# A change to a kernel

A Trainium2 kernel in raw Bass for eight cores. Each change is traced through the code before it is run; then its result is given, and at the end why.

## The inputs

From the reference program:

~~~python
D_MODEL = 2048
BATCH = 4
SEQ = 2048
DEPTH = 1
GRID_W = 64
CTX_LEN = 256
HEAD_DIM = 128
N_Q_HEADS = 12
N_KV_HEADS = 4
Q_PER_KV = N_Q_HEADS // N_KV_HEADS
N_FOURIER_GROUPS = 4
FOURIER_GROUP_DIM = 128
ATTN_WIDTH = N_Q_HEADS * HEAD_DIM
KV_WIDTH = N_KV_HEADS * HEAD_DIM
FOURIER_WIDTH = N_FOURIER_GROUPS * FOURIER_GROUP_DIM
IN_WIDTH = ATTN_WIDTH + 2 * KV_WIDTH + FOURIER_WIDTH
MIX_WIDTH = ATTN_WIDTH + FOURIER_WIDTH
D_FF = 4 * D_MODEL
Q_BLOCK = 128
ROPE_THETA = 10000.0
ROPE_AXIS_DIM = HEAD_DIM // 2
N_MOD = 6
EPS = 1e-6
kernel_name = "hybrid_gqa_fourier_dit_prefix_layer"
def setup_inputs(seed: int = 0) -> dict:
    key = jax.random.key(seed)
    ks = jax.random.split(key, 16)
    f32 = jnp.float32
    n = lambda k, shape, s: jax.random.normal(k, shape, f32) * s
    return {
        "x": n(ks[0], (BATCH, SEQ, D_MODEL), 1.0),
        "c": n(ks[1], (BATCH, D_MODEL), 1.0),
        "ctx": n(ks[2], (BATCH, CTX_LEN, D_MODEL), 1.0),
        "c_ctx": n(ks[3], (D_MODEL,), 1.0),
        "w_ada": n(ks[4], (DEPTH, D_MODEL, N_MOD * D_MODEL), D_MODEL ** -0.5),
        "b_ada": n(ks[5], (DEPTH, N_MOD * D_MODEL), 0.02),
        "norm1_g": 1.0 + n(ks[6], (DEPTH, D_MODEL), 0.02),
        "w_in": n(ks[7], (DEPTH, D_MODEL, IN_WIDTH), D_MODEL ** -0.5),
        "q_norm_g": 1.0 + n(ks[8], (DEPTH, HEAD_DIM), 0.02),
        "k_norm_g": 1.0 + n(ks[9], (DEPTH, HEAD_DIM), 0.02),
        "w_fourier": n(ks[10], (DEPTH, N_FOURIER_GROUPS, FOURIER_GROUP_DIM, FOURIER_GROUP_DIM), FOURIER_GROUP_DIM ** -0.5),
        "w_out": n(ks[11], (DEPTH, MIX_WIDTH, D_MODEL), MIX_WIDTH ** -0.5),
        "norm2_g": 1.0 + n(ks[12], (DEPTH, D_MODEL), 0.02),
        "w_mlp1": n(ks[13], (DEPTH, D_MODEL, D_FF), D_MODEL ** -0.5),
        "w_mlp2": n(ks[14], (DEPTH, D_FF, D_MODEL), D_FF ** -0.5),
        "final_norm_g": 1.0 + n(ks[15], (D_MODEL,), 0.02),
    }
~~~

## The kernel

This version passes the check below. Parts that the changes do not touch are left out, as marked.

~~~python
import heapq
from itertools import chain
import numpy as np
from contextlib import ExitStack
import concourse.bass as bass
import concourse.mybir as mybir
from concourse.bass_utils import run_bass_kernel_spmd
F32 = mybir.dt.float32
BF16 = mybir.dt.bfloat16
ALU = mybir.AluOpType
AF = mybir.ActivationFunctionType
AX = mybir.AxisListType
D = 2048
# ... lines 14 to 18 left out
EPS = 1e-6
# ... lines 20 to 22 left out
TAIL = {'pe': 0.164, 'act': 0.12, 'dve': 0.09, 'pool': 0.15, 'sp': 0.0}
# ... lines 24 to 27 left out
class Rec:
    def __init__(self, nc):
        self.nc = nc
        self.ops = []
        self.base = {}
        self.dma_cnt = {}
        self.level = 0.0
        self.lag = 0
    def buf(self, name, off, shape, dt=F32):
# ... lines 37 to 66 left out
    def add(self, eng, fn, reads=(), writes=(), dur=0.1, dma=None, nbytes=0, level=None, after=(), far=((), ())):
# ... lines 68 to 75 left out
        self.ops.append(dict(i=i, eng=eng, fn=fn, r=r, w=w, dur=dur, dma=dma, nbytes=nbytes, ev=ev, after=after,
                             prio=(self.level if level is None else level, i + self.lag)))
# ... lines 78 to 84 left out
    def mms(self, items, level=None, more=False):
        dur = 0.0
        for o, l, r, a, b in items:
            n = self.fs(r)
            c = max(n / 2.4 + 1.5, 26) / 1e3
            if r.dtype == F32:
                c *= 4
            if l.shape[1] == 32:
                c /= 4
            dur += c
        if items[0][1].shape[1] == 32:
            dur += 0.2
        def fn(e):
            for o, l, r, a, b in items:
                ins = e.matmul(o, lhsT=l, rhs=r, start=a, stop=b, skip_group_check=more)
            return ins
        self.add('pe', fn, [x for it in items for x in (it[1], it[2])], [it[0] for it in items], dur, level=level)
    def acc(self, out, pairs, step=4, level=None):
        n = len(pairs)
        for k in range(0, n, step):
            self.mms([(out, l, r, q == 0, q == n - 1) for q, (l, r) in list(enumerate(pairs))[k:k + step]], level)
    def trs(self, items, ident, level=None):
# ... lines 107 to 111 left out
    def act(self, out, in_, func, scale=1.0, bias=None, accum=None, level=None):
        kw = {}
        reads, writes = [in_], [out]
        dur = 0.051 + self.fs(in_) / 1.2e3
        if not isinstance(scale, float):
            reads.append(scale)
            dur += 0.108
        if bias is not None:
            kw['bias'] = bias
            if not isinstance(bias, float):
                reads.append(bias)
        if accum is not None:
            kw['accum_out'] = accum
            writes.append(accum)
            dur += 0.19
        self.add('act', lambda e: e.activation(out=out, in_=in_, func=func, scale=scale, **kw), reads, writes, dur, level=level)
    def tt(self, out, a, b, op, eng='dve', level=None):
        n = self.fs(out)
        if eng == 'dve':
            half = not self.inps(a, b) and all(x.dtype == BF16 for x in (out, a, b))
            dur = (n / (2 if half else 1) + 80 + 58 * self.inps(a, b)) / 960.
        else:
            dur = 0.25 + n * 1.85e-3
        self.add(eng, lambda e: e.tensor_tensor(out=out, in0=a, in1=b, op=op), [a, b], [out], dur, level=level)
    def stt(self, out, a, s, b, op0, op1, level=None):
        self.add('dve', lambda e: e.scalar_tensor_tensor(out=out, in0=a, scalar=s, in1=b, op0=op0, op1=op1),
                 [a, b] + ([] if isinstance(s, float) else [s]), [out], (self.fs(out) + 64 + 58 * self.inps(a, b)) / 960., level=level)
    def ts(self, out, a, s1, s2, op0, op1=None, level=None):
        kw = {} if op1 is None else dict(op1=op1)
        self.add('dve', lambda e: e.tensor_scalar(out=out, in0=a, scalar1=s1, scalar2=s2, op0=op0, **kw),
                 [a] + [s for s in (s1, s2) if s is not None and not isinstance(s, float)], [out],
                 (self.fs(out) / (1 if self.inps(a) else 2) + 64) / 960., level=level)
    def copy(self, out, in_, eng='dve', level=None):
        if eng == 'act':
            self.add('act', lambda e: e.copy(out=out, in_=in_), [in_], [out], 0.051 + self.fs(in_) / 1.2e3, level=level)
        else:
            self.add('dve', lambda e: e.tensor_copy(out=out, in_=in_), [in_], [out], (self.fs(out) + 50) / 960., level=level)
    def inps(self, *aps):
        return any(self.base[a.tensor.name][0] == 'P' for a in aps)
    def memset(self, out, v, eng='dve', level=None):
        self.add(eng, lambda e: e.memset(out, v), [], [out], 0.1, level=level)
    def dma(self, q, out, in_, key, load=True, level=None, after=(), far=((), ())):
        nb = 4 * 128 * (self.fs(out) if load else self.fs(in_))
        return self.add(q, lambda e: e.dma_start(out=out, in_=in_), [] if load else [in_], [out] if load else [],
                        0.55 if q == 'pool' else 0.45, dma=key, nbytes=nb, level=level, after=after, far=far)
    def graph(self):
# ... lines 158 to 162 left out
        index = {s: {c: k for k, c in enumerate(sorted(cuts[s]))} for s in cuts}
        lastw = {s: [None] * len(index[s]) for s in cuts}
        rd = {s: [[] for _ in index[s]] for s in cuts}
        for op in self.ops:
            i, eng, deps = op['i'], op['eng'], {}
# ... lines 168 to 219 left out
        for _ in range(PASSES):
# ... lines 221 to 230 left out
    def list_schedule(self, took):
# ... lines 232 to 251 left out
        while len(order) < len(ops):
# ... lines 253 to 263 left out
            while pend[e] and pend[e][0][0] <= t:
                _, p, i = heapq.heappop(pend[e])
# ... lines 266 to 270 left out
            done = free[e] + TAIL[e]
            if op['dma'] is not None:
                issued[e].append((free[e], i))
                done = free[e] + took[i]
            op['t1'] = done
            order.append(op)
            for q in succ[i]:
                if i not in ops[q]['pre']:
                    est[q] = max(est[q], free[e])
                else:
                    same = ops[q]['eng'] == e and op['dma'] is None
                    to = ops[q]['eng']
# ... lines 283 to 287 left out
    def plan(self):
# ... lines 289 to 296 left out
        for op in self.order:
            eng = op['eng']
# ... lines 299 to 328 left out
    def emit(self, stack):
# ... lines 330 to 334 left out
        dsem = {k: stack.enter_context(nc.semaphore('d_' + str(k))) for k in self.dma_cnt}
        per = {e: [o for o in self.order if o['eng'] == e] for e in ENGS}
        def run(name, eng):
            for op in per[name]:
                for kind, a, b, q in op['waits']:
                    if kind == 1:
                        eng.wait_ge(esem[a], self.sig[q])
                    else:
                        eng.wait_ge(dsem[a], b)
                ins = op['fn'](eng)
                if op['dma'] is not None:
                    ins.then_inc(dsem[op['dma']], 16)
                elif op['i'] in self.sig:
                    ins.then_inc(esem[name], 1)
            if name == 'sp':
                for k, v in self.dma_cnt.items():
                    if k.startswith('out'):
                        eng.wait_ge(dsem[k], v)
        with nc.Block() as block:
            @block.tensor
            def _(e):
                run('pe', e)
            @block.scalar
            def _(e):
                run('act', e)
            @block.vector
            def _(e):
                run('dve', e)
            @block.gpsimd
            def _(e):
                run('pool', e)
            @block.sync
            def _(e):
                run('sp', e)
ORDER = [8, 14, 10, 12, 9, 15, 11, 13, 0, 6, 2, 4, 1, 7, 3, 5, 16, 17]
KSEQ = [4, 5, 8, 7, 9, 6, 10, 0, 11, 1, 12, 2, 13, 3, 14, 15, 16, 17]
KORDER = [ORDER[n] for n in KSEQ if n < 16]
NPAIR = 32
GROUPS = [10, 9, 9, 4]
KH = max(GROUPS)
QUADS = (3, 0, 1, 2)
DORDER = [(0, 1, 2, 3, 4, 5, 6, 7), (7, 6, 1, 0, 3, 2, 5, 4), (0, 1, 2, 3, 4, 5, 6, 7)]
# ... lines 377 to 382 stand in the diff
        [(12, 4, 'pool', 2), (0, 4, 'dve', 4), (4, 4, 'dve', 4), (8, 4, 'dve', 4)],
        [(12, 4, 'pool', 2), (0, 4, 'dve', 4), (4, 4, 'dve', 4), (8, 4, 'dve', 4)]]
CB = {}
CF = {}
def _slots():
    o = 0
    for n, w in (('ident', 128), ('ones', 128), ('selb', 384), ('dft2', 16), ('rr2', 8)):
        CB[n] = (o, w)
        o += w
    CB['_'] = (o, 0)
# ... lines 393 to 396 left out
    CF['_'] = (o, 0)
_slots()
def build_program():
    nc = bass.Bass("TRN2", target_bir_lowering=False)
    R = Rec(nc)
    def din(name, shape, dt=F32):
        return nc.dram_tensor(name, list(shape), dt, kind="ExternalInput").ap()
    xt_d = din("xt", [18 * 128, 2048])
    xo_d = din("xo", [2 * 128, 16 * 512])
    wada_d = din("w_ada", [48 * 128, 16 * 256])
# ... lines 407 to 413 stand in the diff
    wf_d = din("w_f", [128, 512])
    cb_d = din("cb", [128, CB['_'][0]])
    cf_d = din("cf", [128, CF['_'][0]])
    ropek_d = din("rope_k", [8 * 128, 256])
    ropeq_d = din("rope_q", [128, 1024])
    ct_d = din("dft_c", [128, 4 * 512])
    st_d = din("dft_s", [128, 4 * 512])
    idf_d = din("ident", [128, 128])
    rr_d = din("dft_r", [1, 4 * 512])
    ccsc_d = din("dft_ch", [128, 256])
    mid_d = nc.dram_tensor("mid", [32 * 128, 512], F32, kind="Internal").ap()
    out_d = nc.dram_tensor("out", [2 * 16 * 128, 512], F32, kind="ExternalOutput").ap()
    with ExitStack() as st:
        slab_bytes = 207 * KB + 768
        st.enter_context(nc.sbuf_tensor("slab", [128, slab_bytes // 4], F32))
        R.sb0 = nc.sbuf_base - slab_bytes
        psum = [st.enter_context(nc.psum_tensor("ps_%d" % b, [128, 512], F32)) for b in range(8)]
        PS = [p[:, :] for p in psum]
        for b in range(8):
            R.base[PS[b].tensor.name] = ('P', b * 2048)
        PSB = [p[:, :].bitcast(BF16) for p in psum]
        o = [0]
        def small(name, shape, dt=F32):
            n = int(np.prod(shape)) * (2 if dt == BF16 else 4)
            b = R.buf(name, o[0], shape, dt)
            o[0] += -(-n // 32) * 32
            return b
        cb = small('cb', [CB['_'][0]], BF16)
        cf = small('cf', [CF['_'][0]])
        modcol = small('modcol', [6, 16, 2])
        gs = small('gs', [16, 2])
        gs2 = small('gs2', [16])
        stat = small('stat', [18, 6])
        qst = small('qst', [16, 12])
        rcol = small('rcol', [4, 2])
        buc = small('buc', [4])
# ... lines 450 to 455 stand in the diff
        SQA = small('sqa', [512])
        o_sqa = o[0] - 2 * KB
        assert o[0] <= 11.5 * KB, o[0]
        def cbv(n):
            return cb[:, CB[n][0]:CB[n][0] + CB[n][1]]
        def cfv(n):
            return cf[:, CF[n][0]:CF[n][0] + CF[n][1]]
        ident, ones = cbv('ident'), cbv('ones')
        dft2, rr2 = cbv('dft2'), cbv('rr2')
# ... lines 465 to 467 left out
        def at(name, kb, shape, dt=F32):
            return R.buf(name, int((kb - 0.5 if kb < 144 else kb) * KB), shape, dt)
        H = [at('h_%d' % i, 12 + 4 * i, [16, 128], BF16) for i in range(8)]
        WU = at('wu', 60, [16, 512], BF16)
        WV = at('wv', 76, [16, 512], BF16)
        WK = at('wk', 92, [16, 512], BF16)
# ... lines 474 to 476 left out
        HF = [at('hf_%d' % i, 52 + 4 * i, [16, 128], BF16) for i in range(2)]
        qT = [at('qT_%d' % i, kb, [4, 1024], BF16) for i, kb in enumerate((76, 92, 100))]
        mixF = at('mixF', 84, [4, 1024], BF16)
# ... lines 480 to 484 left out
        XS = [at('xs_%d' % i, kb, [16, 128]) for i, kb in enumerate((144, 152, 160, 192, 176, 184))]
        XI = [4, 1, 5, 2, 0, 3, 0, 1, 2, 3, 0, 1, 2, 3, 0, 1, 1, 0]
        SQ = [at('sqx_%d' % i, kb, [16, 128], BF16) for i, kb in enumerate((168, 200))]
        Y = [at('y_%d' % i, 176 + 2 * i, [512]) for i in range(4)]
        YL = Y + [at('yl_%d' % i, kb, [512]) for i, kb in enumerate((186, 190, 172, 174))]
        YK = [at('yk_%d' % i, kb, [512]) for i, kb in enumerate((168, 170, 174))]
# ... lines 491 to 495 left out
        BK, BKC, BVD = [at(n, 194 + 2 * i, [512]) for i, n in enumerate(('bk', 'bkc', 'bvd'))]
        BQ = [R.buf('bq_0', o_sqa, [512]), at('bq_1', 196, [512])]
        ROP = [at('rope_%d' % i, 200 + i, [2, 128]) for i in range(2)]
        RQ = [at('ropeq_%d' % i, 198 + 6 * i, [4, 128]) for i in range(2)]
        ROG = [at('ropeg_%d' % i, 202 + i, [256]) for i in range(2)]
        UA = at('ua', 204, [512])
        CT = at('dftc', 144, [4, 512], BF16)
        ST = at('dfts', 148, [4, 512], BF16)
        AB = [at('ab_%d' % i, 156 + i, [512], BF16) for i in range(4)]
        WCS = at('wcs', 204, [3, 4, 128], BF16)
        RR = at('rr', 152, [4, 512], BF16)
        WFT = at('wft', 156, [512])
# ... lines 508 to 514 stand in the diff
        H21 = [at('h2_1', 140, [4, 512], BF16), at('h2_2', 192, [12, 512], BF16)]
        SQN = [at('sqn_%d' % i, 204 + i, [512], BF16) for i in range(2)]
        SQB = at('sqb', 206, [512], BF16)
        TMP = [BV, cf[:, CF['qg'][0]:CF['qg'][0] + 512]]
        HSA = at('hs_a', 144, [8, 512], BF16)
        HS1 = at('hs_1', 152, [8, 512], BF16)
        HS2 = at('hs_2', 176, [8, 512], BF16)
        WC = [at('wc_%d' % i, 60 + 8 * i, [4, 8, 128], BF16) for i in range(2)]
        WRAW = [at('wr_%d' % i, 12 + 5 * i, [2, KH, 128], BF16) for i in range(4)]
        WSUM = [at('ws_%d' % i, 32 + 2.5 * i, [KH, 128], BF16) for i in range(4)]
        A2 = [at('a2_%d' % i, kb, [KH, 512], BF16) for i, kb in enumerate((76, 86, 96, 42, 108, 118, 128))]
        AL = at('al', 52, [8, 512], BF16)
        PL = [A2[c][:, KH - 1, :] for c in range(7)] + [AL[:, i, :] for i in range(8)] + [at('al_1', 188, [512], BF16)]
        PLS = [PL[7:11], PL[11:15], PL[0:4], PL[4:7] + PL[15:16]]
        TT = ([at('tt_%d' % i, kb, [512]) for i, kb in enumerate((106, 184, 186, 204))] + TMP + [SQA])
        W2L = [at('wl_%d' % i, kb, [n, 8, 128], BF16) for i, (kb, n) in enumerate(((140, 2), (200, 2), (138, 1), (12, 5), (108, 2), (76, 4)))]
        AR = [at('ar_%d' % i, (60 + 2 * i) if i < 8 else (36 + 2 * i), [512]) for i in range(12)]
        AF_ = {k: at('accf_%d' % i, kb, [4, 512]) for i, (k, kb) in enumerate((((0, 0), 60), ((1, 0), 68), ((0, 2), 144), ((1, 2), 152),
                                                                            ((0, 1), 160), ((0, 3), 168), ((1, 1), 176), ((1, 3), 192)))}
        TN = [at('tn_%d' % i, 96 + 2 * i, [512]) for i in range(2)]
        def ACCF(tg, d):
            return AF_[tg, d // 4][:, d % 4, :]
        def ACC(tg, d):
            return A1[:, d, :] if tg else A0[d // 8][:, d % 8, :]
        def H2(tg, k):
            if tg == 0:
                return H20[:, k, :]
            return H21[0][:, k, :] if k < 4 else H21[1][:, k - 4, :]
        def rows(t, i, n=128):
            return t[i * n:(i + 1) * n, :]
        cnt = {}
        def rot(name, n):
            cnt[name] = cnt.get(name, -1) + 1
            return cnt[name] % n
        R.level = 0
# ... lines 550 to 556 left out
        def ada(i, slots, key, dlevel, level, banks, after=(), parts=1):
# ... lines 558 to 580 left out
        def bias_rows(w, bank, level, br=BR):
# ... lines 582 to 586 left out
        def bias_bc(sel, bank, dst, br=BR):
# ... lines 588 to 593 left out
        def load_win(cbk, dst, key, level, after=()):
# ... lines 595 to 601 left out
        last = []
        for i in range(8):
            last = ada(8 + i, AD0, 'ada', 0.0, 0.0, [7, 6], last)
            if i % 2 == 0:
                last = load_quarter(WV, wv_d, i // 2, 'wv', 0.0, last)
        def evac(out, in_, which, n=2):
# ... lines 608 to 623 left out
        def qk(bank, y, rstd, bias, rope, g2, dst, late=False, slot=None, on_act=False):
# ... lines 625 to 656 left out
        def uprime(n):
            t = ORDER[n]
            R.level = 0.95
            s3, ha, hb, x, hf = stat[:, n, :], hs[n - 1], hs[n], XS[XI[n]], HF[n // 2 % 2]
# ... lines 661 to 680 left out
        NLATE = 8
        def vu(n):
# ... lines 683 to 688 left out
            sq = SQ[n % 2 if n < NLATE else 0]
# ... lines 690 to 692 left out
            s3 = stat[:, n, :]
# ... lines 694 to 736 left out
        last = load_win(3, WK, 'wk', 0.1, last)
        links = {n: keys[n]() for n in range(NF)}
        for q in range(4):
            last = load_quarter(WU, wu_d, q, 'wu', 0.1, last)
# ... lines 741 to 748 left out
        for i in range(8):
            last = ada(i, AD0[0:2], 'adz', 0.2, 0.5, [7, 6], last, 2)
# ... lines 751 to 764 left out
        R.level = 1.6
# ... lines 766 to 818 left out
        def q_block(cbk, pbanks, tbanks, tiles=range(8)):
            w = WQ[cbk % 2]
            bq = BQ[cbk % 2]
            if cbk:
                bias_rows(w, tbanks[rot('tq', len(tbanks))], R.level)
                bias_bc(selb[0], tbanks[rot('tq', len(tbanks))], bq)
            for t in tiles:
                h, rstd = hslot[t]
                b = pbanks[rot('pq', len(pbanks))]
                R.acc(PS[b], [(h[:, k, :], w[:, k, :]) for k in range(16)])
                yield qk(b, Y[rot('yd', 4)], rstd, bq, RQ[t // 4][:, t % 4, :], qg2, qT[cbk][:, :, t * 128:(t + 1) * 128])
        def load_rq(i):
            R.dma('sp', RQ[i].rearrange("p k n -> p (k n)"), ropeq_d[:, 512 * i:512 * (i + 1)], 'ropeq%d' % i)
        load_rq(0)
        load_rq(1)
        R.level = 1.8
        done = None
        for out in q_block(0, [0, 1, 2], [6, 7], range(4)):
            if done:
                done(6 + rot('tq', 2))
            done = out
        done(6 + rot('tq', 2))
        load_wq(1, 1.85)
        def side():
            q = chain(q_block(0, [6, 7], [7, 6], range(4, 8)), q_block(1, [6, 7], [7, 6]), q_block(2, [6, 7], [7, 6]))
            na, nq, done = 23, 0, None
            for u in range(24):
                while nq < 20 and nq < 2 + u:
                    if done:
                        done(6 + rot('tq', 2))
                    done = next(q)
                    nq += 1
                    if nq == 4:
                        load_wq(2, 1.95)
                if nq == 20 and done:
# ... lines 854 to 872 stand in the diff
            kv = hd // 3
            q = qT[hd // 4][:, hd % 4, qg * 512:(qg + 1) * 512]
            ob = [3 + rot('ob', 3) for _ in range(2)]
            for ci, ch in enumerate(ORDER):
                sb = rot('sb', 3)
                pt = PT[rot('pt', 7)]
                if ci in (4, 13):
# ... lines 880 to 885 stand in the diff
                R.lag = 0
                for f in range(2):
                    R.mms([(PS[ob[f]][:, i * 129:(i + 1) * 129], pt[:, (2 * f + i) * 128:(2 * f + i + 1) * 128], V[:, ci, kv, 0:129],
                            ci == 0 and i == 0, ci == 17 and i == 1) for i in range(2)])
            ot = OT[u % 2]
            for f in range(2):
                o3 = PS[ob[f]][:, 0:258].rearrange("p (i d) -> p i d", i=2)
                rc = rcol[:, rot('rc', 4), :]
                R.add('dve', lambda e, o_=rc.unsqueeze(2), i_=o3[:, :, 128:129]: e.reciprocal(out=o_, in_=i_), [o3], [rc], 0.1)
                for i in range(2):
                    R.stt(ot[:, 2 * f + i, :], o3[:, i, 0:128], rc[:, i:i + 1], BV[:, kv * 128:(kv + 1) * 128], ALU.mult, ALU.add)
            def out(ot=ot, q=q):
                b = 6 + rot('tq', 2)
                R.trs([(PSB[b][:, i * 128:(i + 1) * 128], ot[:, i, :]) for i in range(4)], ident)
# ... lines 900 to 990 stand in the diff
                self.P, self.Q, self.R = [PS[3 * (n % 2) + i] for i in range(3)]
                self.rhs = dict(m5=b22, m2=b11, m3=b3, m4=b4, m1=b1, m6=b6, m7=b7)
                wa, wb = WRAW[2 * (n % 2)], WRAW[2 * (n % 2) + 1]
                half = lambda w, i: w.rearrange("p a k n -> p (a k n)")[:, i * kh * 128:(i + 1) * kh * 128]
                self.a22, self.a11, self.a12, self.a21 = half(wa, 0), half(wa, 1), half(wb, 0), half(wb, 1)
                self.w = wa, wb
            def load(self, i):
                n = 2 * self.kh * 128
                return R.dma('pool', self.w[i].rearrange("p a k n -> p (a k n)")[:, 0:n], self.src[:, n * i:n * i + n], 'wr%d' % (2 * (self.n % 2) + i))
            def sums(self):
                n = self.kh * 128
                self.s1, self.s5, self.s2 = [flat(WSUM[rot('ws', 4)])[:, 0:n] for _ in range(3)]
                R.tt(self.s1, self.a11, self.a22, ALU.add)
                R.tt(self.s5, self.a11, self.a12, ALU.add)
                R.tt(self.s2, self.a21, self.a22, ALU.add)
                R.tt(self.a12, self.a22, self.a12, ALU.subtract)
                R.tt(self.a21, self.a11, self.a21, ALU.subtract)
            def product(self, bank, w, m, start, stop):
                r = self.rhs[m]
                for k in range(0, self.kh, 4):
                    R.mms([(bank, w[:, i * 128:(i + 1) * 128], r[i], start and i == 0, stop and i == self.kh - 1)
                           for i in range(k, min(k + 4, self.kh))], more=not start)
            def first(self):
                self.s, self.r = temp(), temp()
                self.product(self.P, self.a22, 'm4', True, True)
                R.copy(self.s, self.P, 'act')
            def second(self):
                self.product(self.Q, self.a11, 'm3', True, True)
                R.tt(self.s, self.s, self.Q, ALU.add)
            def mid(self):
                self.product(self.R, self.s1, 'm1', True, True)
                self.take_r()
                self.product(self.P, self.s5, 'm5', False, True)
                self.take_12()
                self.product(self.Q, self.s2, 'm2', False, True)
                self.take_21()
            def last(self):
                self.product(self.P, self.a12, 'm7', False, True)
# ... lines 1029 to 1034 stand in the diff
                self.dst = dst
                super().__init__(n, rows(w1_d, pair), 8, pick(*B11), pick(*B22), pick(*B12), pick(*two(HSA)), pick(*two(HS1)), pick(*two(HS2)), pick(*B21))
            def take_r(self):
                R.copy(self.r, self.R, 'act')
            def take_12(self):
                t = temp()
                R.tt(t, self.P, self.s, ALU.subtract)
                squared(self.dst[2], t, t)
            def take_21(self):
                R.tt(self.s, self.Q, self.s, ALU.subtract)
                squared(self.dst[3], self.s, self.s)
            def take_11(self):
                t = temp()
                R.tt(t, self.r, self.P, ALU.subtract)
                squared(self.dst[0], t, t)
            def take_22(self):
                R.tt(self.r, self.r, self.Q, ALU.subtract)
                squared(self.dst[1], self.r, self.r)
                if len(self.dst) == 7:
                    a2_sums(self.dst)
        class Down(Unit):
            def __init__(self, n, g, d, kh):
                self.d, self.g = d, g
                pick = lambda c: [A2[c][:, i, :] for i in range(kh)]
                super().__init__(n, rows(w2_d, 8 * g + d), kh, *[pick(c) for c in (0, 1, 2, 3, 4, 5, 6)])
                self.spots = [(0, d), (1, d), (0, d + 8), (1, d + 8)]
                self.end = g == len(GROUPS) - 2
                self.slot = 0 if self.end else 4 * PLACE[g][DORDER[g].index(d)]
                self.at = [ACCF(*k) if self.end else AR[self.slot + i] for i, k in enumerate(self.spots)]
                self.col = [f(d + 8 * i) for f in (gcol, ncol) for i in range(2)]
# ... lines 1065 to 1070 left out
            def keep(self, i):
                if not self.end and not (self.g == 0 and self.d in STAY):
                    tg, d = self.spots[i]
                    t = tg * 16 + d
                    R.dma('sp', rows(mid_d, t), self.at[i], 'as%d' % (self.slot + i), load=False, far=((), (t,)))
            def take(self, i, c, src):
                R.stt(self.at[i], src, self.col[c], self.at[i], ALU.mult, ALU.add)
            def take_r(self):
                self.take(0, 0, self.R)
                self.take(3, 1, self.R)
                self.take(1, 2, self.s)
                self.take(2, 3, self.s)
            def take_12(self):
                self.take(1, 0, self.P)
                self.keep(1)
            def take_21(self):
                self.take(2, 1, self.Q)
                self.keep(2)
            def take_11(self):
                self.take(0, 2, self.P)
                self.keep(0)
            def take_22(self):
                self.take(3, 3, self.Q)
                self.keep(3)
        units = []
        base = 0
        plain = NPAIR - GROUPS[-1]
# ... lines 1098 to 1104 left out
        def load(i, half):
            if i < len(units):
                if half == 0:
                    made[i] = units[i][0](i, *units[i][1:])
                return made[i].load(half)
        def load_late(k, after=()):
# ... lines 1111 to 1144 left out
        def stage_b(d, tg, lo=0, hi=512):
# ... lines 1146 to 1149 left out
        for n, (tg, lo, hi) in enumerate(PARTS):
            w = hi - lo
            for d in range(16):
# ... lines 1153 to 1157 left out
                else:
                    sq = SQN[rot('sqn', 2)][:, lo:hi]
# ... lines 1160 to 1189 left out
def _consts():
# ... lines 1191 to 1203 left out
    half = []
    for h in range(2):
# ... lines 1206 to 1224 left out
        s1 = np.zeros((128, 128), f)
        s0[0::32] = 1.0
        s1[1::32] = 1.0
        o = CB['selb'][0]
        cb[:, o:o + 384] = np.concatenate([s0, s1, s1 - s0], axis=1)
        o = CB['dft2'][0]
        cb[:, o:o + 16] = np.concatenate([C[:, 512:514], S[:, 512:514]], axis=1).reshape(4, 128, 4).transpose(1, 0, 2).reshape(128, 16)
        o = CB['rr2'][0]
        cb[0, o:o + 8] = rr[:, 512:514].reshape(8)
        half.append(dict(dft_c=tab(C), dft_s=tab(S), dft_r=np.ascontiguousarray(rr[:, 0:512].reshape(1, 2048).astype(f)), cb=cb,
                         rope_k=np.ascontiguousarray(rope[order].astype(f).reshape(16, 128, 128)[KORDER].reshape(8, 2, 128, 128).transpose(0, 2, 1, 3).reshape(1024, 256)),
                         rope_q=np.ascontiguousarray(rope[order[0:1024]].astype(f).reshape(8, 128, 128).transpose(1, 0, 2).reshape(128, 1024))))
    _CONST_CACHE.update(half=half, ch=np.ascontiguousarray(ch.astype(f)))
    return _CONST_CACHE
def _in_maps(x, c, ctx, c_ctx, w_ada, b_ada, norm1_g, w_in, q_norm_g, k_norm_g, w_fourier,
             w_out, norm2_g, w_mlp1, w_mlp2, final_norm_g):
    K = _consts()
    f = np.float32
    A = lambda a: np.ascontiguousarray(np.asarray(a, dtype=f))
    x, c, ctx, c_ctx = A(x), A(c), A(ctx), A(c_ctx)
    perm = np.concatenate([np.arange(a * 64 + g * 32, a * 64 + g * 32 + 32) for g in range(2) for a in range(2)])
    swap = np.concatenate([np.arange(64, 128), np.arange(0, 64)])
    def cols(w, n):
        w = np.asarray(w, dtype=f)
        return A(w.reshape(16, 128, -1, n).transpose(2, 1, 0, 3)).reshape(-1, 16 * n)
    win = A(w_in[0]).copy()
    for hd in range(16):
        win[:, hd * 128:(hd + 1) * 128] = win[:, hd * 128 + perm]
# ... lines 1253 to 1258 stand in the diff
    for g, size in enumerate(GROUPS[:-1]):
        q = t2[at:at + size].transpose(4, 2, 3, 1, 0, 5).reshape(8, 128, 4, size * 128)[:, :, list(QUADS)]
# ... lines 1261 to 1267 stand in the diff
    for g in (q_norm_g[0], k_norm_g[0]):
        g = np.asarray(g, dtype=f)[perm]
        gg.append(np.broadcast_to(np.concatenate([g, g[swap]])[None, :], (128, 256)))
    maps = []
    for core in range(8):
        b, h = core // 2, core % 2
        order = _order(h)
        xb = x[b][order]
        tile = lambda a: a.reshape(-1, 128, 16, 128).transpose(0, 3, 2, 1).reshape(-1, 2048)
        cf = np.zeros((128, CF['_'][0]), f)
        put = lambda n, a: cf.__setitem__((slice(None), slice(CF[n][0], CF[n][0] + CF[n][1])), a)
        put('g1', col(norm1_g[0]))
        put('g2', col(norm2_g[0]))
        put('fg', col(final_norm_g))
        put('bada', np.asarray(b_ada[0], dtype=f).reshape(96, 128).T)
        put('c', np.stack([c[b], c_ctx], axis=0).reshape(2, 16, 128).transpose(2, 1, 0).reshape(128, 32))
# ... lines 1284 to 1287 left out
        m = dict(shared)
        m.update(K['half'][h])
        m.update(ident=np.eye(128, dtype=f), xt=A(np.concatenate([tile(xb), tile(ctx[b])], axis=0)),
                 xo=A(xb[0:1024].reshape(2, 512, 16, 128).transpose(0, 3, 2, 1)).reshape(256, 8192), cf=cf)
        maps.append(m)
    return maps
def unpack(results):
    out = np.zeros((BATCH, SEQ, D), np.float32)
    for core in range(8):
        b, h = core // 2, core % 2
        o = np.asarray(results[core]["out"]).reshape(2, 16, 128, 512).transpose(0, 3, 1, 2).reshape(NOWN, D)
# ... lines 1299 to 1306 left out
~~~

## The check

Each version is built for the chip and then run in the instruction-level simulator with its race detector on. The run must end, and the outputs must be finite and agree with the reference within bounds. A version can fail by a data race, a semaphore race, a deadlock, NaN or inf, wrong values, a read of memory that it has not written, or a refusal by the build. The simulator fills memory that was never written with NaN and refuses most reads of bytes that still belong to an earlier tile.

## Change 1, to the kernel above

~~~diff
--- before.py
+++ after.py
@@ -377,6 +377,8 @@
 STAY = (6, 7)
 PLACE = [(0, 1, 2, 0, 1, 2, 0, 1), (1, 0, 2, 1, 0, 2, 1, 0)]
 BETWEEN = {(1, 0): (2,), (2, 0): (0, 1, 3)}
+KO = [4, 5, 6, 7, 0, 1, 2, 3, 12, 13, 14, 15, 8, 9, 10, 11]
+NSTR = 6
 PARTS = [(0, 0, 512), (1, 0, 256), (1, 256, 384), (1, 384, 512)]
 LAST = [[(12, 4, 'pool', 1), (0, 4, 'dve', 2), (4, 4, 'dve', 2), (8, 4, 'dve', 2)],
         [(12, 4, 'pool', 1), (0, 4, 'dve', 2), (4, 4, 'dve', 2), (8, 4, 'dve', 2)],
@@ -407,7 +409,7 @@
     win_d = din("w_in", [4 * 128, 16 * 512])
     wv_d = din("w_v", [128, 16 * 512])
     wu_d = din("w_u", [128, 16 * 512])
-    wout_d = din("w_out", [4 * 128, 16 * 512])
+    wout_d = din("w_out", [8 * 128, 4 * 1024])
     w1_d = din("w1", [NPAIR * 128, 4 * 1024])
     w2_d = din("w2", [(len(GROUPS) - 1) * 8 * 128, 4 * KH * 128])
     w2l_d = din("w2l", [128, 16 * 1024])
@@ -450,6 +452,7 @@
         dft2s = small('dft2s', [16], BF16)
         BV = small('bv', [512])
         ng = small('ng', [16])
+        ng1 = small('ng1', [16])
         st_ = small('silu', [16, 2], BF16)
         shp = small('shp', [16, 32], BF16)
         IDF, RHO = [R.buf(n_, o[0] + 512 * i, [128]) for i, n_ in enumerate(('identf', 'rho'))]
@@ -508,7 +511,9 @@
         CCS = at('ccs', 158, [256])
         PT = [at('pt_%d' % i, (168, 169, 170, 171, 172, 173, 206)[i], [512], BF16) for i in range(7)]
         OT = [at('ot_%d' % i, 174 + i, [4, 128], BF16) for i in range(2)]
-        WO = [at('wo_%d' % i, 12 + 16 * i, [16, 512], BF16) for i in range(4)]
+        OB = {c: at('ob_' + c, kb, [8, 512], BF16) for c, kb in (('b4', 42), ('b1', 50), ('b6', 58), ('b3', 66), ('b7', 192))}
+        OTT = [at('os_%d' % i, 160 + 2 * i, [512]) for i in range(3)]
+        SQA2 = at('sqa2', 200, [512])
         A0 = [at('acc_0', 144, [8, 512]), at('acc_1', 176, [8, 512])]
         A1 = at('acc_2', 108, [16, 512])
         H20 = at('h2_0', 160, [16, 512], BF16)
@@ -854,19 +859,23 @@
                     done(6 + rot('tq', 2))
                     done = None
                 yield
-                while na < 48 and na - 23 < min(1.2 * u, 12 + 1.0 * (u - 10)):
+                while na < 48 and na - 23 < min(1.2 * u, 12 + 1.3 * (u - 10)):
                     ada(na, AD1, 'adb', 2, 2, [6, 7])
                     na += 1
-                if u == 11 or u >= 20:
-                    c, half = (2, None) if u == 11 else ((3, 0, 1, 1)[u - 20], None if u < 22 else u - 22)
-                    for e in range(2):
-                        if half in (None, e):
-                            R.dma('pool', WO[c][:, 8 * e:8 * e + 8, :].rearrange("p k n -> p (k n)"), rows(wout_d, c)[:, 4096 * e:4096 * (e + 1)], 'wo%d_%d' % (c, e))
                 yield
         R.level = 2
         SC = float(128) ** -0.5
         late = []
         sides = side()
+        def mix(k, tg):
+            return (qT + [mixF])[k // 4][:, k % 4, tg * 512:(tg + 1) * 512]
+        def osum(c, i):
+            a, b = KO[i], KO[8 + i]
+            x, y, op = dict(b4=((a, 0), (b, 0), ALU.subtract), b1=((a, 0), (b, 1), ALU.add), b6=((a, 0), (a, 1), ALU.add),
+                            b3=((b, 1), (a, 1), ALU.subtract), b7=((b, 0), (b, 1), ALU.add))[c]
+            R.tt(OB[c][:, i, :], mix(*x), mix(*y), op)
+        osums = [(19, c, i) for i in range(4) for c in ('b4', 'b6', 'b1', 'b3', 'b7')] + [(19, c, i) for i in range(4, 8) for c in ('b6', 'b4')]
+        osums += [(17 + i, c, i) for i in range(4, 8) for c in ('b3', 'b1', 'b7')]
         AHEAD = 60
         for u in range(2 * NQH):
             hd, qg = u // 8 * 4 + u % 4, u // 4 % 2
@@ -880,6 +889,8 @@
                     next(sides, None)
                 if ci == 2 and late:
                     late.pop(0)()
+                if ci > 2 and ci % 3 != 1 and osums and osums[0][0] <= u:
+                    osum(*osums.pop(0)[1:])
                 R.lag = -AHEAD
                 R.mms([(PS[sb], kT[:, kv, ch * 128:(ch + 1) * 128], q, True, True)])
                 R.act(pt, PS[sb], AF.Exp, scale=SC)
@@ -900,91 +911,9 @@
                 R.copy(q, PSB[b][:, 0:512])
             late.append(out)
         late.pop(0)()
-        R.level = 3
-        for tg in range(2):
-            for d in (8, 12, 0, 4):
-                dst = A1[:, d:d + 4, :] if tg else A0[d // 8][:, d % 8:d % 8 + 4, :]
-                R.dma('sp', dst.rearrange("p k n -> p (k n)"), rows(xo_d, tg)[:, d * 512:(d + 4) * 512], 'xo%d_%d' % (tg, d))
-        def square_sum(a, i, ps):
-            if i == 0:
-                R.act(SQA, a, AF.Square)
-                return
-            sq = SQN[rot('sqn', 2)]
-            R.act(sq, a, AF.Square)
-            if i < 14:
-                R.tt(SQB if i == 13 else SQA, SQA, sq, ALU.add, eng='pool')
-            if i == 13:
-                R.mms([(ps, ones, SQB, True, False)])
-            if i > 13:
-                R.mms([(ps, ones, sq, False, i == 15)])
-        def rstd_row(ps):
-            R.act(ps, ps, AF.Ln, scale=1.0 / D, bias=EPS)
-            R.act(ps, ps, AF.Exp, scale=-0.5)
-        def mix(k, tg):
-            return (qT + [mixF])[k // 4][:, k % 4, tg * 512:(tg + 1) * 512]
-        def norm2(tg):
-            rstd_row(PS[6 + tg])
-            for d in range(16):
-                s = rot('tmp', 2)
-                tm = TMP[s]
-                R.tt(tm, ACC(tg, d), PS[6 + tg], ALU.mult)
-                R.act(H2(tg, d), tm, AF.Identity, scale=gs2[:, d:d + 1], bias=modcol[:, 3, d, 0:1])
-        for tg in range(2):
-            for d in [(d_ + 8) % 16 for d_ in range(16)]:
-                R.level = 3
-                b = rot('db', 3)
-                R.acc(PS[b], [(WO[d // 4][:, k, (d % 4) * 128:(d % 4) * 128 + 128], mix(k, tg)) for k in range(16)])
-                a = ACC(tg, d)
-                R.stt(a, PS[b], modcol[:, 2, d, 0:1], a, ALU.mult, ALU.add)
-                square_sum(a, (d + 8) % 16, PS[6 + tg])
-            norm2(tg)
-        R.level = 3
-        for tg in range(2):
-            for d in (8, 12, 0, 4):
-                src = A1[:, d:d + 4, :] if tg else A0[d // 8][:, d % 8:d % 8 + 4, :]
-                R.dma('sp', mid_d[(tg * 16 + d) * 128:(tg * 16 + d + 4) * 128, :].rearrange("(g p) n -> p g n", p=128),
-                      src, 'ms%d_%d' % (tg, d), load=False, far=((), range(tg * 16 + d, tg * 16 + d + 4)))
-        h0, h21 = H20, H21[1]
-        B11, B21, B12, B22 = [h0[:, 0:4, :], h0[:, 4:8, :]], [h0[:, 8:12, :], h0[:, 12:16, :]], [H21[0], h21[:, 0:4, :]], [h21[:, 4:8, :], h21[:, 8:12, :]]
-        def two(buf):
-            return [buf[:, 0:4, :], buf[:, 4:8, :]]
-        def combine(dst, a, b, op):
-            for d_, a_, b_ in zip(dst, a, b):
-                R.tt(d_, a_, b_, op)
-        R.ts(ng, modcol[:, 5, :, 0], -1.0, None, ALU.mult)
-        R.level = 4
-        gcol, ncol = (lambda d: modcol[:, 5, d, 0:1]), (lambda d: ng[:, d:d + 1])
+        for _, c, i in osums:
+            osum(c, i)
         flat = lambda a: a.rearrange("p k n -> p (k n)")
-        def temp():
-            return TT[rot('tt', len(TT))]
-        def squared(dst, src, tmp):
-            R.act(tmp, src, AF.Relu)
-            R.act(dst, tmp, AF.Square)
-        def slots(j):
-            return [A2[c][:, j, :] for c in range(7)]
-        def a2_sums(of):
-            b11, b22, b12, b21, s1, s2, s3 = of
-            R.tt(s2, b11, b12, ALU.add)
-            R.tt(s3, b21, b22, ALU.add)
-            R.tt(b21, b11, b21, ALU.subtract)
-            R.tt(s1, b11, b22, ALU.add)
-            R.tt(b12, b22, b12, ALU.subtract)
-        for p in range(2):
-            R.dma('pool', WC[p].rearrange("p q k n -> p (q k n)"), rows(w1_d, p), 'wc%d' % p)
-        combine(two(HSA), B11, B21, ALU.subtract)
-        for tg in range(2):
-            for p in range(2):
-                for f in range(2):
-                    b = rot('ab', 6)
-                    qd = [QUADS.index(2 * f), QUADS.index(2 * f + 1)]
-                    R.acc(PS[b], [(WC[p][:, qd[k // 8], k % 8, :], H2(tg, k)) for k in range(16)])
-                    squared(A2[((0, 3), (2, 1))[tg][f]][:, p, :], PS[b], TT[rot('tc', 3)])
-        combine(two(HS1), B11, B22, ALU.add)
-        combine(B21, B21, B22, ALU.add)
-        combine(two(HS2), B11, B12, ALU.add)
-        combine(B12, B22, B12, ALU.subtract)
-        for p in range(2):
-            a2_sums(slots(p))
         class Unit:
             def __init__(self, n, src, kh, b11, b22, b3, b4, b1, b6, b7):
                 self.n, self.src, self.kh = n, src, kh
@@ -1029,6 +958,147 @@
                 self.take_11()
                 self.product(self.Q, self.a21, 'm6', False, True)
                 self.take_22()
+        R.level = 3
+        R.ts(ng1, modcol[:, 2, :, 0], -1.0, None, ALU.mult)
+        def spot(tg, d, n=1):
+            return A1[:, d:d + n, :] if tg else A0[d // 8][:, d % 8:d % 8 + n, :]
+        for tg, d, n in ((0, 8, 4), (0, 12, 4), (1, 0, 4), (0, 0, 4), (0, 4, 4), (1, 8, 1), (1, 9, 3), (1, 4, 4), (1, 12, 4)):
+            R.dma('sp', spot(tg, d, n).rearrange("p k n -> p (k n)"), rows(xo_d, tg)[:, d * 512:(d + n) * 512], 'xo%d_%d' % (tg, d))
+        def square_sum(a, i, ps, total=SQA):
+            if i == 0:
+                R.act(total, a, AF.Square)
+                return
+            sq = SQN[rot('sqn', 2)]
+            R.act(sq, a, AF.Square)
+            if i < 14:
+                R.tt(SQB if i == 13 else total, total, sq, ALU.add, eng='pool')
+            if i == 13:
+                R.mms([(ps, ones, SQB, True, False)])
+            if i > 13:
+                R.mms([(ps, ones, sq, False, i == 15)])
+        def rstd_row(ps):
+            R.act(ps, ps, AF.Ln, scale=1.0 / D, bias=EPS)
+            R.act(ps, ps, AF.Exp, scale=-0.5)
+        def norm2(tg):
+            rstd_row(PS[6 + tg])
+            for d in range(16):
+                s = rot('tmp', 2)
+                tm = TMP[s]
+                R.tt(tm, ACC(tg, d), PS[6 + tg], ALU.mult)
+                R.act(H2(tg, d), tm, AF.Identity, scale=gs2[:, d:d + 1], bias=modcol[:, 3, d, 0:1])
+        counts = [0, 0]
+        def ready(tg, d):
+            a, t = spot(tg, d)[:, 0, :], tg * 16 + d
+            square_sum(a, counts[tg], PS[6 + tg], SQA2 if tg else SQA)
+            counts[tg] += 1
+            R.dma('sp', rows(mid_d, t), a, 'ms%d' % rot('ms', 8), load=False, far=((), (t,)))
+        class Out(Unit):
+            def __init__(self, d):
+                part = lambda h, tg: [mix(k, tg) for k in KO[8 * h:8 * h + 8]]
+                pick = lambda c: [OB[c][:, i, :] for i in range(8)]
+                super().__init__(d, rows(wout_d, d), 8, part(0, 0), part(1, 1), *[pick(c) for c in ('b3', 'b4', 'b1', 'b6', 'b7')])
+                self.spots = [(0, d), (1, d), (0, d + 8), (1, d + 8)]
+                self.col = [w[:, d + 8 * i:d + 8 * i + 1] for w in (modcol[:, 2, :, 0], ng1) for i in range(2)]
+            def first(self):
+                self.s = OTT[rot('ott', 3)]
+                self.product(self.P, self.a22, 'm4', True, True)
+                R.copy(self.s, self.P, 'act')
+            def take(self, i, c, src, done=True):
+                tg, d = self.spots[i]
+                a = spot(tg, d)[:, 0, :]
+                R.stt(a, src, self.col[c], a, ALU.mult, ALU.add)
+                if done:
+                    ready(tg, d)
+            def take_r(self):
+                self.take(0, 0, self.R, False)
+                self.take(3, 1, self.R, False)
+                self.take(1, 2, self.s, False)
+                self.take(2, 3, self.s, False)
+            def take_12(self):
+                self.take(1, 0, self.P)
+            def take_21(self):
+                self.take(2, 1, self.Q)
+            def take_11(self):
+                self.take(0, 2, self.P)
+            def take_22(self):
+                self.take(3, 3, self.Q)
+            def plain(self, tg):
+                for nb, (wa, wb) in enumerate(((self.a11, self.a12), (self.a21, self.a22))):
+                    b = rot('db', 6)
+                    R.acc(PS[b], [((wa, wb)[i // 8][:, i % 8 * 128:i % 8 * 128 + 128], mix(KO[i], tg)) for i in range(16)])
+                    d = self.d + 8 * nb
+                    a = spot(tg, d)[:, 0, :]
+                    R.stt(a, PS[b], modcol[:, 2, d, 0:1], a, ALU.mult, ALU.add)
+                    ready(tg, d)
+        outs = [Out(d) for d in range(8)]
+        for d in range(8):
+            outs[d].d = d
+        for d in range(2):
+            outs[d].load(0)
+            outs[d].load(1)
+        outs[0].sums()
+        outs[0].first()
+        for d in range(NSTR):
+            u = outs[d]
+            if d > 1:
+                u.first()
+            if d:
+                outs[d - 1].last()
+                if d > 0:
+                    outs[d + 1].load(1)
+            else:
+                outs[1].first()
+            u.second()
+            u.mid()
+            if d + 1 < NSTR:
+                outs[d + 1].sums()
+            outs[d + 2].load(0)
+        outs[NSTR - 1].last()
+        outs[NSTR + 1].load(1)
+        for tg in range(2):
+            for d in range(NSTR, 8):
+                outs[d].plain(tg)
+            norm2(tg)
+        h0, h21 = H20, H21[1]
+        B11, B21, B12, B22 = [h0[:, 0:4, :], h0[:, 4:8, :]], [h0[:, 8:12, :], h0[:, 12:16, :]], [H21[0], h21[:, 0:4, :]], [h21[:, 4:8, :], h21[:, 8:12, :]]
+        def two(buf):
+            return [buf[:, 0:4, :], buf[:, 4:8, :]]
+        def combine(dst, a, b, op):
+            for d_, a_, b_ in zip(dst, a, b):
+                R.tt(d_, a_, b_, op)
+        R.ts(ng, modcol[:, 5, :, 0], -1.0, None, ALU.mult)
+        R.level = 4
+        gcol, ncol = (lambda d: modcol[:, 5, d, 0:1]), (lambda d: ng[:, d:d + 1])
+        def temp():
+            return TT[rot('tt', len(TT))]
+        def squared(dst, src, tmp):
+            R.act(tmp, src, AF.Relu)
+            R.act(dst, tmp, AF.Square)
+        def slots(j):
+            return [A2[c][:, j, :] for c in range(7)]
+        def a2_sums(of):
+            b11, b22, b12, b21, s1, s2, s3 = of
+            R.tt(s2, b11, b12, ALU.add)
+            R.tt(s3, b21, b22, ALU.add)
+            R.tt(b21, b11, b21, ALU.subtract)
+            R.tt(s1, b11, b22, ALU.add)
+            R.tt(b12, b22, b12, ALU.subtract)
+        for p in range(2):
+            R.dma('pool', WC[p].rearrange("p q k n -> p (q k n)"), rows(w1_d, p), 'wc%d' % p)
+        combine(two(HSA), B11, B21, ALU.subtract)
+        for tg in range(2):
+            for p in range(2):
+                for f in range(2):
+                    b = rot('ab', 6)
+                    qd = [QUADS.index(2 * f), QUADS.index(2 * f + 1)]
+                    R.acc(PS[b], [(WC[p][:, qd[k // 8], k % 8, :], H2(tg, k)) for k in range(16)])
+                    squared(A2[((0, 3), (2, 1))[tg][f]][:, p, :], PS[b], TT[rot('tc', 3)])
+        combine(two(HS1), B11, B22, ALU.add)
+        combine(B21, B21, B22, ALU.add)
+        combine(two(HS2), B11, B12, ALU.add)
+        combine(B12, B22, B12, ALU.subtract)
+        for p in range(2):
+            a2_sums(slots(p))
         class Up(Unit):
             def __init__(self, n, pair, dst):
                 pick = lambda *parts: [t[:, i, :] for t in parts for i in range(4)]
@@ -1253,6 +1323,8 @@
     col = lambda a: np.asarray(a, dtype=f).reshape(16, 128).T
     t1 = np.asarray(w_mlp1[0], dtype=f).reshape(2, 8, 128, NPAIR, 2, 128).transpose(3, 2, 4, 0, 1, 5).reshape(NPAIR, 128, 4, 1024)
     w1 = A(t1[:, :, list(QUADS)]).reshape(NPAIR * 128, 4096)
+    to = np.asarray(w_out[0], dtype=f).reshape(16, 128, 2, 8, 128)[KO].reshape(2, 8, 128, 2, 8, 128).transpose(4, 2, 3, 0, 1, 5).reshape(8, 128, 4, 1024)
+    wo = A(to[:, :, list(QUADS)]).reshape(1024, 4096)
     t2 = np.asarray(w_mlp2[0], dtype=f).reshape(NPAIR, 2, 128, 2, 8, 128)
     w2 = np.zeros((len(GROUPS) - 1, 8, 128, 4 * KH * 128), f)
     at = 0
@@ -1261,7 +1333,7 @@
         w2[g, :, :, 0:4 * size * 128] = q.reshape(8, 128, -1)
         at += size
     w2l = A(t2[at:].transpose(2, 3, 4, 1, 0, 5)).reshape(128, 16 * 1024)
-    shared = dict(w_ada=cols(w_ada[0], 256), w_in=cols(win[:, 0:2048], 512), w_v=cols(win[:, 2048:2560], 512), w_u=cols(win[:, 2560:], 512), w_out=cols(w_out[0], 512), w1=w1,
+    shared = dict(w_ada=cols(w_ada[0], 256), w_in=cols(win[:, 0:2048], 512), w_v=cols(win[:, 2048:2560], 512), w_u=cols(win[:, 2560:], 512), w_out=wo, w1=w1,
                   w2=w2.reshape(-1, 4 * KH * 128), w2l=w2l, w_f=A(np.asarray(w_fourier[0]).transpose(1, 0, 2)).reshape(128, 512),
                   dft_ch=K['ch'])
     gg = []
~~~

### Trace

1. The diff, hunk by hunk:
   - Constants: `KO` and `NSTR = 6` are added.
   - `wout_d` becomes [1024, 4096].
   - `ng1` adds 64 B to the small area.
   - `WO` is replaced by `OB` (42, 50, 58, 66, 192 KB), `OTT` (160 to 166) and `SQA2` (200).
   - `side()` runs ada at rate 1.3 and loses the `wo` loads.
   - `osum`/`osums` run on the vector engine from u = 19.
   - The output projection becomes class `Out(Unit)`: WRAW, WSUM, banks 0-5, sums of squares in 6 and 7, and stores keyed `ms0..7`.
   - The norm2 and first-MLP blocks move below it.
   - The host packs `wo`.

2. Small area. Printed items: cb 664 bf16 = 1328, padded to 1344; modcol 768; gs 128; gs2 64; stat 448; qst 768; rcol, buc, dft2s 96; BV 2048; ng, ng1, silu 192; shp 1024; SQA 2048. Sum 8928 B. The limit is 11776 B, leaving 2848 for `cf`. Names used for `cf`: g1, g2, fg 48, bada 96, c 32, `qg` and its neighbour 512 = 688 columns = 2752 B. Total 11680, 96 B under. The full CF list is left out, so this closes only for the named entries.

3. Is the host layout the one `Unit` expects? `to` has axes (d, p, column half, k half, 8, 128), so quad = 2·column half + k half, the same form as `t1`. QUADS (3,0,1,2) puts a22, a11 in the first 2048 columns and a12, a21 in the second. `load(i)` reads `src[:, 2048*i:2048*i+2048]`, and `half` cuts 1024 each. Row chunks follow `[KO]`, and `part` uses `KO[8*h:8*h+8]`. They agree.

4. Algebra. `osum`: b4 = b11-b21, b1 = b11+b22, b6 = b11+b12, b3 = b22-b12, b7 = b21+b22. `Out` passes b3, b4, b1, b6, b7 in the signature's order. With P = m4+m5 and Q = m3+m2: C12 = P-s, C21 = Q-s, C11 = R-(P+m7), C22 = R-(Q+m6), where s = m3+m4. `take_r` adds +g(d)R to spot 0, +g(d+8)R to spot 3, -g(d)s to spot 1, -g(d+8)s to spot 2. The four takes then use cols 0, 1, 2, 3 on spots 1, 2, 0, 3. All signs match. `ng1` is written before any take, and ada(47) comes at u = 21, when 24 < 25.2.

5. Do the `osum` reads precede the head outputs? A head is written back at ci 2 of the next u. Slots per u are ci 3,5,6,8,9,11,12,14,15,17, ten in all.
   - u = 19 and 20 take the first twenty, i = 0..3: heads 4-7 and mixF. Heads 4-7 finished at u = 15.
   - u = 21 takes eight of b6/b4, i = 4..7. The latest source is head 11 of qg 0, computed at u = 19 and written at u = 20, ci 2.
   - (21, i=4) needs head 8 of qg 1: u = 20, written at u = 21, ci 2, before ci 15. i = 5 and 6 follow the same step at 22 and 23.
   - i = 7 carries 24 and runs in the flush after `late.pop(0)()`.
   
   Every source is written first.

6. Does `OB` overwrite live bytes? b4 (42 to 50) overlaps h_7 at 40 to 44. The q blocks read H while `nq < 2 + u`, so nq reaches 20 at u = 18, and b4 is first written at u = 19. RQ0 at 198 and BQ1 at 196 under b7 also end there. The locations of WQ, AD1, V and kT are left out. Old WO covered 44 to 60 from u = 11 and 60 to 76 from u = 20, which fits WQ lying there and finished by u = 18. Whether an AD1 slot meets 192 to 200 cannot be read here.

7. Weights, by hand. Units 0 and 1 are fully loaded.
   - d = 0: first(0) came before, then first(1), second(0), mid(0), sums(1), and load(0) of 2 replaces a22/a11 of unit 0, last read by first(0) and second(0).
   - d = 1: last(0) reads a12, a21, then outs[2].load(1), second, mid, sums(2), outs[3].load(0).
   - d = 3: first(3), last(2), outs[4].load(1), then the same pattern.
   - d = 5: first(5), last(4), outs[6].load(1), second, mid, no sums, outs[7].load(0). After the loop come last(5) and outs[7].load(1).
   
   Units 6 and 7 never run `sums`, so a12 and a21 stay raw for `plain`, which uses (a11,a12) for d and (a21,a22) for d+8. WSUM has four slots for three names, and sums(d+1) follows mid(d), the last reader.

8. PSUM. Unit parity gives banks 0-2 and 3-5. first(2) starts bank 0 after last(0) read it. `product(..., False, True)` adds to bits set by the bank's own earlier m4 or m3. The Trainium skill's PSUM page says a first matmul clears bits across its whole bank; every group here fills its own bank, and the sums in 6 and 7 are separate, so none is cleared in mid-sum.

9. Sum of squares. Each tg gets 2 per Strassen unit (12) and 4 from `plain`: 16. At count 12 and 13 the total passes through SQA or SQA2 into SQB, and the ones matmuls run at 13, 14, 15. tg 0 is complete before `norm2(0)`. SQB is shared, but tg 1 reaches 13 only after tg 0's matmul has read it in recorded order. Each square is taken after the final take of its spot: `take_r` passes False.

10. Overlaps after the projection. `norm2(0)` writes H20, 160 to 176, over OTT, whose last reader is mid(5). `norm2(1)` writes 192 to 204 over b7 and SQA2, both finished. OB at 58 to 74 falls to WC after the last product. A1 starts at 107.5 KB, past qT_2, which ends there. The xo loads cover 0..15 of both tg, with 8 and 9..11 split.

11. Stores: `'ms%d' % rot('ms', 8)` issues 32 stores over 8 semaphores, four each. Store 8 reads another tile than store 0, so no data edge links them. The DMA page says two DMAs in flight on one semaphore can meet a wait for the first with increments of the second. Does anything order them? `emit` waits on `dsem[a]` at `b`, and the edges come from the left-out part of `graph` and from `add`. A chain per key there would close this. The printed lines neither show nor exclude it. About two units of work lie between such stores, but spacing is no ordering.

12. DRAM `mid`: each store declares `far=((), (t,))` for t = tg*16+d, the form `keep` uses, and 32 distinct t cover what the old block stores covered.

13. Weighing. Algebra, layout, load rotation, head timing and bank use all close. The riskiest new access is the reused `ms` semaphore, with the AD1 location against b7 next; neither is shown to fail. The 96-byte margin in step 2 is third. The riskiest data access, `osum` on freshly written heads, closes by the `17 + i` thresholds. The forecast is a pass, with a semaphore race as the main alternative.

Verdict before the run: it passes the check (chance of passing: 75 in 100).

### Result

The version failed with a semaphore race.

~~~text
SemaphoreRace: SP (I-18445) waits for semaphore $164 d_ms2 >= 32, which can be met by SP (I-18410) (incremented it to 16), SP (I-18426) (incremented it to 32) and also by SP (I-18426) (incremented it to 32), SP (I-18442) (incremented it to 48): on hardware the wait may pass after either.
~~~

## Trying a fix

Step 11 found this in `'ms%d' % rot('ms', 8)`: stores I-18410, I-18426 and I-18442 share d_ms2, so the 32 awaited by I-18445 can include the third's increments. Each store needs its own key; pairing neighbouring tiles needs only 16, one semaphore above the passing version's total.

~~~diff
--- before.py
+++ after.py
@@ -989,8 +989,10 @@
         counts = [0, 0]
         def ready(tg, d):
-            a, t = spot(tg, d)[:, 0, :], tg * 16 + d
-            square_sum(a, counts[tg], PS[6 + tg], SQA2 if tg else SQA)
+            square_sum(spot(tg, d)[:, 0, :], counts[tg], PS[6 + tg], SQA2 if tg else SQA)
             counts[tg] += 1
-            R.dma('sp', rows(mid_d, t), a, 'ms%d' % rot('ms', 8), load=False, far=((), (t,)))
+            if d % 2:
+                t = tg * 16 + d - 1
+                R.dma('sp', mid_d[t * 128:(t + 2) * 128, :].rearrange("(g p) n -> p g n", p=128), spot(tg, d - 1, 2),
+                      'ms%d_%d' % (tg, d // 2), load=False, far=((), (t, t + 1)))
         class Out(Unit):
             def __init__(self, d):
~~~

Each of the 16 keys now carries one store, so a wait for 16 on it has a single source. Tile d - 1 is always finished in recorded order before odd d, and no pair crosses an `A0` block. The `ms`, `xo` and `wo` keys total 25 against 24 in the passing version, a small budget risk. A second fault that the race hid, such as the unseen `AD1` location or a later wait, weighs more. Chance of passing: 83 in 100.

The patched version passed the check.

The pass confirms that one store per key removes the race, with steps 2 and 6 unharmed; the patched version was not run on a chip. It cures the fault: no count mixes two stores. "Each store needs its own key" was stricter than the rule: a shared key is also safe where each store that a wait does not count is ordered after that wait or after the stores that it counts. It gives up part of the per-tile storing: an even tile's store also waits for its odd neighbour, and 16 stores replace 32. The semaphore budget held, though the run does not show how much is left.

## Why change 1 failed

The deciding rule is on the Trainium skill's page "DMA: Bandwidth & Descriptors": the engines of a DMA finish independently, so two DMAs in flight on one semaphore can satisfy a wait early. The wait of I-18445 counts I-18410 and I-18426; I-18442 is ordered neither after that wait nor after the completion of those two. The lines that build the edges are left out, so it is the message that shows that no such order exists.

Before the change, `'ms%d_%d' % (tg, d)` gave each block store a key of its own, used once.

By the same page a chip could be harmed: the wait may pass while the first or second store is incomplete, leaving stale or overwritten data (not run).

The trace in hindsight. Step 11 left the race open with "A chain per key there would close this". Step 13 turned that into "neither is shown to fail" and forecast a pass.

The printed code gave evidence against an automatic chain. The `'ada'` loads are put in issue order by hand: `last = ada(8 + i, AD0, 'ada', 0.0, 0.0, [7, 6], last)`. `ready` passes no `after=`. Keys such as `'wr%d'` and `'as%d'` follow a buffer slot, whereas `rot('ms', 8)` follows no buffer.

Step 11's "About two units of work" between stores of one key is right. An `Out` unit makes four stores with 56 matmuls. A `plain` call makes two with 32, so four calls hold 128 matmuls against 112 for two units. As step 11 says, that spacing gives no order.

Steps 2 and 6 left space and overlap doubts; the message reports neither, and the patched version passes with those lines kept.

To carry over. When a change lets DMAs of different buffers rotate over a few semaphore keys, check every wait for an intermediate count: each DMA on the key that the wait does not count must be ordered after the wait, or after the completion of the DMAs that it counts. If neither holds, it is a race; if the printed lines show neither, treat a race as the likely result.
